# A change to a kernel

A Trainium2 kernel in Tile for eight cores. Each change is traced through the code before it is run; then its result is given, and at the end why.

## The inputs

From the reference program:

~~~python
D_MODEL = 1024
BATCH = 1
SEQ = 2048
DEPTH = 1
CHUNK = 64
CONV_CH = 512
CONV_HEADS = 8
CONV_WIDTH = 31
SSM_CH = 512
SSM_GROUP_CH = 16
SSM_GROUPS = SSM_CH // SSM_GROUP_CH
SSM_STATE = 64
D_MIX = CONV_CH + SSM_CH
D_IN = 2 * CONV_CH + SSM_CH
N_EXPERTS = 64
TOP_K = 8
N_ROUTE_GROUPS = 8
TOPK_ROUTE_GROUPS = 4
D_EXPERT = 256
ROUTED_SCALE = 2.5
MOE_BLOCK = 128
NORM_EPS = 1e-6
kernel_name = 'hymba_conformer_s5_moe_block'
_drawn_inputs = setup_float32
def setup_float32(seed: int = 0) -> dict:
    key = jax.random.key(0)
    ks = iter(jax.random.split(key, 40))
    f32 = jnp.float32
    def nrm(shape, scale):
        return jax.random.normal(next(ks), shape, f32) * scale
    def gain(shape):
        return 1.0 + nrm(shape, 0.05)
    L = DEPTH
    G, P, H = SSM_GROUPS, SSM_STATE, SSM_GROUP_CH
    inp = {}
    inp['x'] = nrm((BATCH, SEQ, D_MODEL), 1.0)
    inp['c'] = nrm((BATCH, D_MODEL), 1.0)
    inp['w_ada'] = nrm((L, D_MODEL, 6 * D_MODEL), D_MODEL ** -0.5)
    inp['b_ada'] = nrm((L, 6 * D_MODEL), 0.02)
    inp['g_pre_mix'] = gain((L, D_MODEL))
    inp['g_post_mix'] = gain((L, D_MODEL))
    inp['w_in'] = nrm((L, D_MODEL, D_IN), D_MODEL ** -0.5)
    inp['conv_w'] = nrm((L, CONV_WIDTH, 1, CONV_CH), CONV_WIDTH ** -0.5)
    inp['conv_b'] = nrm((L, CONV_CH), 0.02)
    inp['conv_ln_g'] = gain((L, CONV_CH))
    inp['conv_ln_b'] = nrm((L, CONV_CH), 0.02)
    inp['ssm_a_re'] = -0.5 + nrm((L, G, P), 0.01)
    inp['ssm_a_im'] = jnp.broadcast_to(jnp.pi * jnp.arange(P, dtype=f32), (L, G, P)) + nrm((L, G, P), 0.01)
    inp['ssm_log_dt'] = jax.random.uniform(next(ks), (L, G), f32, minval=math.log(0.001), maxval=math.log(0.1))
    inp['ssm_b_re'] = nrm((L, G, P, H), (2 * H) ** -0.5)
    inp['ssm_b_im'] = nrm((L, G, P, H), (2 * H) ** -0.5)
    inp['ssm_c_re'] = nrm((L, G, H, P), (2 * P) ** -0.5)
    inp['ssm_c_im'] = nrm((L, G, H, P), (2 * P) ** -0.5)
    inp['ssm_d'] = nrm((L, SSM_CH), 1.0)
    inp['ssm_w_glu'] = nrm((L, SSM_CH, SSM_CH), SSM_CH ** -0.5)
    inp['ssm_b_glu'] = nrm((L, SSM_CH), 0.02)
    inp['g_out_conv'] = gain((L, CONV_CH))
    inp['g_out_ssm'] = gain((L, SSM_CH))
    inp['w_out'] = nrm((L, D_MIX, D_MODEL), D_MIX ** -0.5)
    inp['g_pre_ffn'] = gain((L, D_MODEL))
    inp['g_post_ffn'] = gain((L, D_MODEL))
    inp['w_router'] = nrm((L, D_MODEL, N_EXPERTS), D_MODEL ** -0.5)
    inp['b_router'] = nrm((L, N_EXPERTS), 0.01)
    inp['we_gate'] = nrm((L, N_EXPERTS, D_MODEL, D_EXPERT), D_MODEL ** -0.5)
    inp['we_up'] = nrm((L, N_EXPERTS, D_MODEL, D_EXPERT), D_MODEL ** -0.5)
    inp['we_down'] = nrm((L, N_EXPERTS, D_EXPERT, D_MODEL), D_EXPERT ** -0.5)
    inp['ws_gate'] = nrm((L, D_MODEL, D_EXPERT), D_MODEL ** -0.5)
    inp['ws_up'] = nrm((L, D_MODEL, D_EXPERT), D_MODEL ** -0.5)
    inp['ws_down'] = nrm((L, D_EXPERT, D_MODEL), D_EXPERT ** -0.5)
    return inp
def setup_float32(seed=0):
    import zlib
    import numpy as np
    out = dict(_drawn_inputs(seed))
    spreads = {}
    factors = {'ssm_a_re': 5.791, 'ssm_b_glu': 2.85}
    for name, (base, spread) in spreads.items():
        noise = np.random.default_rng([zlib.crc32(name.encode()), seed]).standard_normal(out[name].shape)
        drawn = base * np.exp(spread * noise) if base else spread * noise
        out[name] = __import__('jax').numpy.asarray(drawn.astype(out[name].dtype))
    for name, factor in factors.items():
        out[name] = (out[name] * factor).astype(out[name].dtype)
    return out
def setup_inputs():
    return {k: jnp.asarray(v).astype(jnp.bfloat16) for k, v in setup_float32(0).items()}
~~~

## The kernel

This version passes the check below. Parts that the changes do not touch are left out, as marked.

~~~python
import math
import numpy as np
from concourse import bass, mybir
from concourse.libnrt import PhysicalAddress, get_dma_mask_from_physical, logical_to_physical_core_id
F32 = mybir.dt.float32
F16 = mybir.dt.float16
BF = mybir.dt.bfloat16
I32 = mybir.dt.int32
ACT = mybir.ActivationFunctionType
ALU = mybir.AluOpType
AX = mybir.AxisListType
ALL8 = [list(range(8))]
# ... lines 13 to 27 left out
class Mem:
    def __init__(self, pool, cap):
        self.pool, self.cap, self.used, self.slots, self.ph, self.n = pool, cap, [], {}, (0, 0), 0
        self.top = 0
    def place(self, size, ph):
        late = 94 * 1024
        lows = (0, late, 158 * 1024) if ph[1] < 0.5 else (158 * 1024, 142 * 1024, 126 * 1024, late, 0) if ph[1] < 1 else (late, 0) if ph[1] < 2 or ph[0] > 4 else (0,)
        off = next((s for s in (self.fit(size, ph, low) for low in lows) if s + size <= self.cap), None)
        assert off is not None, ("sbuf full", size, ph)
        self.used.append((off, size, ph))
        self.top = max(self.top, off + size)
        return off
    def fit(self, size, ph, off):
        for o, z, p in sorted(u for u in self.used if u[2][0] <= ph[1] and ph[0] <= u[2][1]):
            if o - off >= size:
# ... lines 43 to 45 left out
    def reserve(self, name, size, off, ph):
        self.slots[name] = ([off], size, [0])
        self.used.append((off, size, ph))
    def hold(self, name, size, ph, bufs=1):
        self.slots[name] = ([self.place(size, ph) for _ in range(bufs)], size, [0])
    def tile(self, shape, dt, name, ph=None, tag=None, bufs=1):
        size = int(np.prod(shape[1:])) * (4 if dt in (F32, I32) else 2)
        size = -(-size // 32) * 32
        ph = ph or self.ph
        key = tag or name
        if key not in self.slots:
            self.slots[key] = ([self.place(size, ph) for _ in range(bufs)], size, [0])
        offs, sz, cnt = self.slots[key]
        assert size <= sz, key
        off = offs[cnt[0] % len(offs)]
        cnt[0] += 1
        self.n += 1
        return self.pool.tile(shape, dt, name="%s_%d" % (name, self.n), offset=off)
class View:
    def __init__(self, mem):
        self.mem, self.ph = mem, (0, 2)
    def tile(self, shape, dt, name, ph=None, tag=None, bufs=1):
        return self.mem.tile(shape, dt, name, ph or self.ph, tag, bufs)
def make_consts(nc, pool):
# ... lines 70 to 84 left out
    c["last"] = nc.vector.tensor_copy(sel8[:], ident[0:8, 0:8].unsqueeze(2).to_broadcast([8, 8, 128]))
    md = np.ones((8, 128, 1), np.float32)
    md[0] = 0
    c["mask_d"] = nc.inline_tensor(md, name="halo_mask")
    c["rank_d"] = nc.inline_tensor(np.tile(np.arange(8, dtype=np.float32)[:, None, None], (1, 128, 1)), name="rank_col")
    c["sel8"] = sel8
    c.update(ones=ones, ident=ident, ident16=ident16, identb=identb, ones16=ones16, mean16=mean16)
    return c
def kernel(tc, ins, outs):
    nc = tc.nc
    pid = nc.partition_id()
    V, S, G, T = nc.vector, nc.scalar, nc.gpsimd, nc.tensor
    with tc.sbuf_pool(name="sb", bufs=1) as sb, \
            tc.psum_pool(name="ps", bufs=1) as ps, \
            tc.tile_pool(name="dr", bufs=1, space=bass.MemoryType.DRAM) as dr:
        keep = Mem(sb, 192 * 1024)
# ... lines 101 to 107 stand in the diff
            keep.hold(name, size, ph, bufs)
        C = make_consts(nc, keep)
        x2 = keep.tile([128, 2, 1024], F32, name="x2", ph=(2, 5))
        h2 = keep.tile([128, 2, 1024], F16, name="h2", ph=(2, 3.1))
        C["yacc"] = dr.tile([2176, 1024], BF, name="yacc")
        mixer(tc, nc, pid, ins, C, keep, ps, dr, x2, h2)
        moe(tc, nc, pid, ins, outs, C, keep, ps, dr, x2, h2)
def rsq(nc, out, ss, n, tmp, first=None):
    V = nc.vector
    t, u = tmp[:, 0], tmp[:, 1]
    (first or V).tensor_scalar(t, ss, 1.0 / n, EPS, op0=ALU.mult, op1=ALU.add)
    V.tensor_scalar(u.bitcast(I32), t.bitcast(I32), 1, None, op0=ALU.arith_shift_right)
    V.tensor_scalar(t, t, 0.5, None, op0=ALU.mult)
    V.tensor_scalar(out.bitcast(I32), u.bitcast(I32), -1.0, 1597463007.0, op0=ALU.mult, op1=ALU.add)
    for _ in range(2):
        V.tensor_tensor(u, out, out, op=ALU.mult)
        V.tensor_tensor(u, u, t, op=ALU.mult)
        V.scalar_tensor_tensor(out, u, 1.5, out, op0=ALU.subtract, op1=ALU.mult)
class After:
    def __init__(self, tc, eng, first):
        self.tc, self.eng, self.first = tc, eng, first
    def __getattr__(self, name):
        f = getattr(self.eng, name)
        def call(*args, **kw):
            r = f(*args, **kw)
            self.tc.add_manual_dep(r.ins, self.first.ins.name,
                                   mybir.DependencyInfo(mybir.DependencyClass.NoSync, mybir.DependencyReason.DATA), reason="order")
            return r
        return call
def mm(ps, name="mm"):
    return ps.tile([128, 512], F32, name=name, tag="mm", bufs=6)
def mm16(ps):
    return ps.tile([128, 1024], F16, name="mmh", tag="mm", bufs=6)
def load_perm(nc, t, src):
    for r in range(8):
        nc.sync.dma_start(t[16 * r:16 * r + 16, :], src[64 * r:64 * r + 64].rearrange("(g h) -> h g", h=16),
                            allow_slow_non_contiguous=True)
def mixer(tc, nc, pid, ins, C, keep, ps, dr, x2, h2):
    V, S, G, T = nc.vector, nc.scalar, nc.gpsimd, nc.tensor
    P = View(keep)
    P.ph = (0, 2)
    TWO_PI = 6.2831850
    MAGIC = 12582912.0
    id16, idb = C["ident16"], C["identb"]
# ... lines 152 to 192 left out
    C["rank"] = keep.tile([128, 1], F32, name="rank", ph=(0, 4))
    D(C["rank"][:], C["rank_d"][bass.ds(pid, 1), :, :].rearrange("a p o -> (a p) o"))
    D(vmask[:], C["mask_d"][bass.ds(pid, 1), :, :].rearrange("a p o -> (a p) o"))
    identE = P.tile([128, 128, 32], BF, name="identE", ph=(0, 1))
    ie = G.tensor_copy(identE[:], idb[:].unsqueeze(2).to_broadcast([128, 128, 32]))
    GE = After(tc, G, ie)
    pA = P.tile([8, 128], BF, name="pA", ph=(0, 1))
    for hf in range(2):
# ... lines 201 to 204 left out
    ptb = ps.tile([128, 1024], BF, name="ptb", tag="trb", bufs=2)
    for j in range(4):
        tl_ = T.transpose(ptb[:, 32 + 32 * j:63 + 32 * j], cw[:, 128 * j:128 * j + 128], idb[0:31, 0:31])
# ... lines 208 to 224 left out
    pta, ptc = mm(ps), mm(ps)
# ... lines 226 to 231 left out
    mall = keep.tile([8, 768], F32, name="mall", ph=(0, 1))
# ... lines 233 to 235 left out
    junk = P.tile([128, 1024], F16, name="junk")
    ss = P.tile([128, 4], F32, name="ss", ph=(0, 0.8))
    V.memset(ss[:], 1.0)
    S.activation(junk[:], x[:, 0, :], ACT.Square, accum_out=ss[:, 0:1])
    junk2 = P.tile([128, 1024], F16, name="junk2", ph=(0, 0.3))
    j2 = After(tc, V, C["last"]).scalar_tensor_tensor(junk2[:], x[:, 1, :], 1.0, x[:, 1, :], op0=ALU.mult, op1=ALU.mult, accum_out=ss[:, 1:2])
    S.activation(junk[0:32, :], xh[:], ACT.Square, accum_out=ss[0:32, 2:3])
# ... lines 243 to 245 left out
    xn = P.tile([128, 2, 1024], F16, name="xn", ph=(0, 0.8))
    xhn = P.tile([32, 1024], F16, name="xhn", ph=(0, 0.8))
    V.tensor_scalar(xn[:, 0, :], x[:, 0, :], rs[:, 0:1], None, op0=ALU.mult)
    V.tensor_scalar(xn[:, 1, :], x[:, 1, :], rs[:, 1:2], None, op0=ALU.mult)
    V.tensor_scalar(xhn[:], xh[:], rs[0:32, 2:3], None, op0=ALU.mult)
    px = []
    for k in range(8):
        if k % 3 == 0:
            pq = mm16(ps)
        px.append(pq[:, 288 * (k % 3):288 * (k % 3) + 288])
        for i in range(2):
            T.transpose(px[k][:, 128 * i:128 * i + 128], xn[:, i, 128 * k:128 * k + 128], id16[:])
        xl_ = T.transpose(px[k][:, 256:288], xhn[:, 128 * k:128 * k + 128], id16[0:32, 0:32])
# ... lines 259 to 262 left out
    ptb = ps.tile([128, 1024], BF, name="ptb", tag="trb", bufs=2)
    TD.transpose(ptb[:, 0:8], pA[:], idb[0:8, 0:8])
    TD.transpose(ptb[:, 8:12], ldtw[:], idb[0:4, 0:4])
# ... lines 266 to 273 left out
    for k in range(8):
        dst = wss[:, k, :, :].rearrange("p j (s h) -> p s j h", s=8)
        src = wins[:, k, :].rearrange("p (s j h) -> p s j h", s=8, j=4)
        if k % 2:
            wl = G.tensor_copy(dst, src)
        elif k % 4:
            S.copy(dst, src)
        else:
            VD.tensor_copy(dst, src)
    ptb = ps.tile([128, 1024], BF, name="ptb", tag="trb", bufs=2)
    T.transpose(ptb[:, 0:8], g1[:], idb[0:8, 0:8])
    T.transpose(ptb[:, 8:24], vec[:], idb[0:16, 0:16])
    g1c = P.tile([128, 8], F32, name="g1c", ph=(0, 0.8))
    V.tensor_copy(g1c[:], ptb[:, 0:8])
    vecs = keep.tile([128, 16], F32, name="vecs", ph=(0, 2))
# ... lines 289 to 300 left out
    ph = P.tile([128, 2, 4, 18], F32, name="ph", ph=(0, 0.9))
# ... lines 302 to 306 left out
    S.activation(ph[:], ph[:], ACT.Sin, scale=TWO_PI)
    mcol = keep.tile([128, 48], F32, name="mcol", ph=(0, 1))
    pt = ps.tile([128, 512], F32, name="pmc", tag="mm", bufs=6)
    for b in range(6):
        T.transpose(pt[:, b * 8:b * 8 + 8], mall[:, b * 128:b * 128 + 128], C["ident"][0:8, 0:8])
# ... lines 312 to 320 left out
    for k in range(8):
        src = px[k][:, 0:256].rearrange("p (i n) -> p i n", i=2)
        dst = hT[:, k, 32:288].rearrange("p (n i) -> p i n", i=2)
        if k % 2:
            S.activation(dst, src, ACT.Identity, bias=mcol[:, k:k + 1], scale=A1[:, k:k + 1])
            ha = S.activation(hT[:, k, 0:32], px[k][:, 256:288], ACT.Identity, bias=mcol[:, k:k + 1], scale=A1[:, k:k + 1])
        else:
            VH.tensor_scalar(dst, src, A1[:, k:k + 1], mcol[:, k:k + 1], op0=ALU.mult, op1=ALU.add)
# ... lines 329 to 344 left out
    VL.reciprocal(den[:], den[:])
# ... lines 346 to 381 left out
    for q in range(6):
        nc.sync.dma_start(C["yacc"][128 * q:128 * q + 128, :], zt[:])
    zs = P.tile([128, 4, 256], F16, name="zs", ph=(0.5, 1))
    for j in range(4):
        pt = mm(ps)
        for k in range(8):
            zl = T.matmul(pt[:, 0:256], wss[:, k, j, :], hT[:, k, 32:288], start=k == 0, stop=k == 7)
        zc = SL.copy(zs[:, j, :], pt[:, 0:256])
# ... lines 390 to 394 left out
    wo = P.tile([128, 8, 1024], BF, name="wo", ph=(0.5, 2))
# ... lines 396 to 404 left out
    gains = {}
    for gname in ("g_post_mix", "g_pre_ffn", "g_post_ffn"):
# ... lines 407 to 409 left out
        gains[gname] = gb
    G.tensor_copy(zt[0:1, 0:1], zall[0:1, 7, 3, 255:256])
    G.memset(zt[0:1, 0:1], 0.0)
    for q in range(6, 17):
        nc.sync.dma_start(C["yacc"][128 * q:128 * q + 128, :], zt[:])
    G.tensor_copy(wo[0:1, 0:8:4, 0:1], zall[0:1, 7, 3, 254:256].unsqueeze(2))
    nc.sync.dma_start(wo[:, 0:4, :], ins["w_out"][0, 0:512, :].rearrange("(k p) n -> p k n", p=128))
    for r in range(8):
        nc.sync.dma_start(wo[16 * r:16 * r + 16, 4:8, :],
                          ins["w_out"][0, 512 + 64 * r:576 + 64 * r, :].rearrange("(g h) n -> h g n", h=16))
    def conv_in(j, T, S):
        pg = mm(ps)
# ... lines 422 to 424 left out
        ta = S.activation(th[:], pg[:, 0:288], ACT.Tanh, scale=0.5)
        pv = mm(ps)
        for k in range(8):
            C["vin"] = T.matmul(pv[:, 0:288], wing[:, k, 128 * j:128 * j + 128], hT[:, k, :], start=k == 0, stop=k == 7)
# ... lines 429 to 433 left out
    pidle = mm(ps)
    TI = After(tc, T, C["vin"])
    for _ in range(8):
        TI.matmul(pidle[:], idb[:], wing[:, 0, 0:512], start=True, stop=True)
    ST = After(tc, S, ta)
    ptb = ps.tile([128, 1024], BF, name="ptb", tag="trb", bufs=2)
    T.transpose(ptb[:, 0:64], cin1[:], idb[0:64, 0:64])
    T.transpose(ptb[:, 64:128], cin2[:], idb[0:64, 0:64])
# ... lines 442 to 462 left out
    for nm, off in (("sin", 0.0), ("cos", 0.25)):
# ... lines 464 to 470 left out
        sl = ST.activation(t[:], t[:], ACT.Sin, scale=TWO_PI)
# ... lines 472 to 479 left out
    V.tensor_copy(Q[:, 112:128], id16[0:16, 0:16])
    Q8 = P.tile([16, 8, 16], BF, name="Q8", ph=(0, 1))
    V.tensor_copy(Q8[:], idb[0:16, 0:16].unsqueeze(1).to_broadcast([16, 8, 16]))
    dgs.append(diag(1, After(tc, G, r2l)))
    zv = zall[:].rearrange("h r g (c t) -> h t g r c", t=8)
    U = P.tile([128, 4, 256], F16, name="U", ph=(0.5, 1))
    for gp in range(2):
        pu = mm(ps)
# ... lines 488 to 490 left out
        ul = ST.copy(U[:, 2 * gp:2 * gp + 2, :].rearrange("p a b -> p (a b)"), pu[:])
    TU = After(tc, T, tu)
    pd = mm(ps)
# ... lines 494 to 498 left out
    pw = ps.tile([128, 1024], F16, name="ptr", tag="trb", bufs=2)
    for g in range(4):
        TU.transpose(pw[:, 128 * g:128 * g + 128], Vp[:, g, 0:8, :].rearrange("p a b -> p (a b)"), id16[:])
        TU.transpose(pw[:, 512 + 128 * g:640 + 128 * g], V2[:, g].rearrange("p a b -> p (a b)"), id16[:])
    S.copy(W1[:].rearrange("p a b -> p (a b)"), pw[:, 0:512])
    V.tensor_copy(W2[:].rearrange("p a b -> p (a b)"), pw[:, 512:1024])
    Tp = P.tile([128, 4, 128], F16, name="Tp", ph=(0.5, 1))
    ptp = mm(ps)
# ... lines 507 to 511 left out
    for g in range(4):
        V.scalar_tensor_tensor(Tp[:, g, :], C["ident"][:], dvec[:, g:g + 1], ptp[:, 128 * g:128 * g + 128], op0=ALU.mult, op1=ALU.add)
# ... lines 514 to 517 left out
    for gp in range(2):
        gs = slice(2 * gp, 2 * gp + 2)
        p1, p2 = mm(ps), mm(ps)
# ... lines 521 to 536 left out
    C["wdn"] = wdn
# ... lines 538 to 545 left out
    def conv(j, dg, T, units=()):
# ... lines 547 to 555 left out
        pt = mm(ps)
# ... lines 557 to 560 left out
        if VTAPS[j]:
            C["yc"] = V.scalar_tensor_tensor(yc[:, j, :], pt[:, 0:256], vecs[:, j:j + 1], acc[:], op0=ALU.add, op1=ALU.add)
# ... lines 563 to 568 left out
    mhl = P.tile([8, 768], F16, name="mhl", ph=(1, 2))
    SR.copy(mhl[:], mall[:])
    gT = P.tile([64, 8, 256], F16, name="gT", ph=(1, 1))
    for k in range(2):
        py = mm(ps)
# ... lines 574 to 581 left out
        pg = ps.tile([128, 1024], F16, name="ptr", tag="trb", bufs=2)
        for t in range(8):
            T.transpose(pg[0:64, 128 * t:128 * t + 128], Y[:, t].rearrange("c g h -> c (g h)"), id16[:])
        for hf in range(2):
            (S.copy if hf else V.tensor_copy)(gT[:, 4 * k + 2 * hf:4 * k + 2 * hf + 2, :].rearrange("p s (c t) -> p t s c", t=8),
                                              pg[0:64, :].rearrange("p (t s c) -> p t s c", t=8, s=4)[:, :, 2 * hf:2 * hf + 2, :])
    rows, units = {}, []
    def unit(t, gb, base, add1, hf):
        pt = mm(ps)
        o = base + 512 * hf
        done = 0
        while done < 512:
            r, f = divmod(o + done, 768)
            n = min(512 - done, 768 - f)
            T.matmul(pt[:, done:done + n], C["sel8"][:, r, :], mhl[:, f:f + n], start=True, stop=True)
            done += n
        sl = slice(512 * hf, 512 * hf + 512)
        if gb is not None:
            rt = P.tile([128, 512], F16, name="rt", ph=(1, 1), bufs=4)
            SR.activation(rt[:], pt[:], ACT.Copy, bias=add1)
            (After(tc, G, wl1) if base == 5120 else G).tensor_tensor(t[:, sl], rt[:], gb[:, sl], op=ALU.mult)
        else:
            SR.copy(t[:, sl], pt[:])
    for nm, base, gname, add1 in [("Gm", 2048, "g_post_mix", 0.0), ("A2", 4096, "g_pre_ffn", 1.0), ("B2", 3072, None, 0.0),
                                  ("Gf", 5120, "g_post_ffn", 0.0)]:
        rows[nm] = keep.tile([128, 1024], F16, name=nm, ph=(1, 5 if nm == "Gf" else 2))
        for hf in range(2):
            units.append((rows[nm], gains.get(gname), base, add1, hf))
    C.update(rows)
# ... lines 611 to 616 left out
        wl0 = fetch_down(range(4), gT[0:1, 7, 252:256].unsqueeze(2))
        col.wait_inc(col.sems[0], 16, acquire=[gB[:]])
    wl1 = fetch_down(range(4, 8), gB[0:1, 3, 252:256].unsqueeze(2))
    SR = After(tc, S, yl)
    for j in (1, 2):
        if j > 1:
            dgs.append(diag(j, VX))
        conv(j, dgs[j][0], After(tc, T, rl2), units)
    dgs.append(diag(3, VX))
    b = P.tile([128, 4, 256], F16, name="b", ph=(1, 2))
    bgh = P.tile([128, 4], F32, name="bgh", ph=(1, 2))
    V.tensor_scalar(bgh[:], bg[:], 0.5, None, op0=ALU.mult)
# ... lines 629 to 635 stand in the diff
        pt = mm(ps)
        for g in range(4):
            T.matmul(pt[:, 0:256], wgp[:, g, j, :], gB[:, g, :], start=g == 0, stop=g == 3)
        sg = P.tile([128, 256], F32, name="sg", ph=(1, 1), tag="sg", bufs=4)
        th = S.activation(sg[:], pt[:, 0:256], ACT.Tanh, scale=0.5, bias=bgh[:, j:j + 1])
        V.scalar_tensor_tensor(b[:, j, :], sg[:], 1.0, gB[:, j, :], op0=ALU.add, op1=ALU.mult)
    epsc = P.tile([128, 1], F32, name="epsc2", ph=(1, 2))
    V.memset(epsc[:], EPS)
    warm = P.tile([128, 1], F32, name="warm0", ph=(1, 1))
    S1 = After(tc, S, th)
    S1.activation(warm[:], epsc[:], ACT.Sqrt)
    conv(3, dgs[3][0], After(tc, T, rl2), units)
    bs = P.tile([128, 4, 256], F16, name="bs", ph=(1, 2))
    VD = After(tc, V, C["yc"])
# ... lines 650 to 653 left out
    def sums(t):
        pss = ps.tile([128, 8], F32, name="pss", tag="mm", bufs=6)
        for i in range(2):
            for j in range(4):
                T.matmul(pss[:, i:i + 1], split(t, j, i), C["ones16"][:, 0:1], start=j == 0, stop=j == 3)
        return pss
    def part(t, i, hf, w0, TT):
        po = mm(ps)
        for j in range(4):
            TT.matmul(po[:], split(t, j, i), wo[:, w0 + j, 512 * hf:512 * hf + 512], start=j == 0, stop=j == 3)
        return po
    pm = mm(ps)
    for j in range(4):
        T.matmul(pm[:, 0:256], C["mean16"][:], yc[:, j, :], start=j == 0, stop=j == 3)
    dd = P.tile([128, 4, 256], F32, name="dd", ph=(1, 1))
    for j in range(4):
        V.tensor_tensor(dd[:, j, :], yc[:, j, :], pm[:, 0:256], op=ALU.subtract)
    sq = P.tile([128, 4, 256], F16, name="sq", ph=(1, 1))
    for j in range(4):
        S.activation(sq[:, j, :], dd[:, j, :], ACT.Square)
    pss = sums(bsq)
    S1.activation(tq[:, 0, 2:4], pss[:, 0:2], ACT.Sqrt, scale=1.0 / 2048, bias=epsc[:])
    V.reciprocal(rab[:, 2:4], tq[:, 0, 2:4])
    def side(i, hf):
        po = part(bs, i, hf, 4, T)
# ... lines 679 to 684 stand in the diff
    sd = P.tile([128, 256], F32, name="sd", ph=(1, 1))
    rt_ = S1.activation(sd[:], pvv[:, 0:256], ACT.Sqrt, bias=epsc[:])
    S2 = After(tc, S, rt_)
    warm = P.tile([128, 1], F32, name="warm3", ph=(1, 1))
    S2.activation(warm[:], epsc[:], ACT.Silu)
    V.reciprocal(sd[:], sd[:])
    a = P.tile([128, 4, 256], F16, name="a", ph=(1, 2))
    asq = P.tile([128, 4, 256], F16, name="asq", ph=(1, 1))
    for j in range(4):
        dm = V.tensor_tensor(dd[:, j, :], dd[:, j, :], sd[:], op=ALU.mult)
        sl_ = S2.activation(a[:, j, :], dd[:, j, :], ACT.Silu, bias=vecs[:, 8 + j:9 + j], scale=vecs[:, 4 + j:5 + j])
    warm = P.tile([128, 1], F32, name="warm1", ph=(2, 2))
    SQ = After(tc, S, sl_)
    SQ.activation(warm[:], epsc[:], ACT.Sqrt)
# ... lines 699 to 706 left out
    SQ.activation(tq[:, 0, 0:2], pss[:, 0:2], ACT.Sqrt, scale=1.0 / 512, bias=epsc[:])
    V.reciprocal(rab[:, 0:2], tq[:, 0, 0:2])
# ... lines 709 to 714 left out
    C["fetch"] = fetch_gate_up
    wgu = P.tile([128, 8, 8, 512], BF, name="wgu", ph=(2, 4))
    C["wgu"] = wgu
    mark = gB[0:1, 3, 254:255]
    wsg = P.tile([128, 8, 512], BF, name="wsg", ph=(2, 3.1))
    wr = P.tile([128, 8, 64], BF, name="wr", ph=(2, 3.1))
    br = P.tile([128, 64], BF, name="br", ph=(2, 3.1))
    for t in (wr, wsg):
        G.tensor_copy(t[0:1, 0, 0:1], mark)
    G.tensor_copy(br[0:1, 0:1], mark)
    G.tensor_copy(wsg[0:1, 0, 256:257], mark)
    nc.sync.dma_start(wr[:], ins["w_router"][0].rearrange("(k p) n -> p k n", p=128))
    nc.sync.dma_start(br[:], ins["b_router"][0, :].partition_broadcast(128))
    nc.sync.dma_start(wsg[:, :, 0:256], ins["ws_gate"][0].rearrange("(k p) n -> p k n", p=128))
    nc.sync.dma_start(wsg[:, :, 256:512], ins["ws_up"][0].rearrange("(k p) n -> p k n", p=128))
# ... lines 730 to 765 stand in the diff
SPILL = 5
EARLY = 4
PIECES = {4: (0, 1), **{b: (b - 3,) for b in range(5, 19)}}
def moe_consts(nc, C, P, G):
    V = nc.vector
    iv = P.tile([128, 16], I32, name="iv", ph=(3, 3.9))
    tokT = P.tile([128, 16], F16, name="tokT", ph=(3, 3.9))
    G.iota(iv[:].rearrange("p (r i) -> p r i", i=2), pattern=[[256, 8], [1, 2]], base=1, channel_multiplier=2)
    G.tensor_copy(tokT[:], iv[:])
    io128 = P.tile([128, 128], F16, name="io128", ph=(3, 3.9))
    G.iota(io128[:], pattern=[[1, 128]], base=0, channel_multiplier=0, allow_small_or_imprecise_dtypes=True)
    ltab = P.tile([128, 128, 2], F16, name="ltab", ph=(3, 3.9))
    G.tensor_scalar(ltab[:], io128[:].unsqueeze(2).to_broadcast([128, 128, 2]), 1.0, None, op0=ALU.add)
    btab = P.tile([128, 16, 128], F16, name="btab", ph=(3, 3.9))
    G.tensor_copy(btab[:], io128[:, 0:16].unsqueeze(2).to_broadcast([128, 16, 128]))
    tri = P.tile([128, 128], F16, name="tri", ph=(3, 3.9))
    G.affine_select(out=tri[:], in_=C["ones16"][:], pattern=[[1, 128]], compare_op=ALU.is_gt, fill=0.0, base=0, channel_multiplier=-1)
    G.tensor_scalar(tri[:], tri[:], 1.0, None, op0=ALU.subtract)
    d0 = P.tile([128, 8, 16], F32, name="d0", ph=(3, 3.9))
    V.memset(d0[:], 1.0)
    V.memset(d0[:, :, 0:1], 0.0)
    one8 = P.tile([128, 8], F32, name="one8", ph=(3, 4))
    V.memset(one8[:], 1.0)
    jm = P.tile([128, 8], F32, name="jm", ph=(3, 3.9))
    G.memset(jm[:], 1.0)
    G.affine_select(out=jm[:], in_=jm[:], pattern=[[-16, 8]], compare_op=ALU.is_ge, fill=0.0, base=0, channel_multiplier=1)
    G.affine_select(out=jm[:], in_=jm[:], pattern=[[16, 8]], compare_op=ALU.is_ge, fill=0.0, base=15, channel_multiplier=-1)
    pidx = P.tile([128, 1], I32, name="pidx", ph=(3, 3.9))
    G.iota(pidx[:], pattern=[[0, 1]], base=0, channel_multiplier=1)
    io72 = P.tile([128, NB], F32, name="io72", ph=(3, 3.9))
    G.iota(io72[:], pattern=[[1, NB]], base=0, channel_multiplier=0, allow_small_or_imprecise_dtypes=True)
    lidx = P.tile([128, 1], F32, name="lidx", ph=(3, 4))
    G.iota(lidx[:], pattern=[[0, 1]], base=2048, channel_multiplier=1, allow_small_or_imprecise_dtypes=True)
    lane0 = P.tile([128, 1], F32, name="lane0", ph=(3, 4))
    G.iota(lane0[:], pattern=[[0, 1]], base=0, channel_multiplier=1, allow_small_or_imprecise_dtypes=True)
    return tokT, io128, ltab, btab, tri, d0, one8, jm, pidx, io72, lidx, lane0
def moe(tc, nc, pid, ins, outs, C, keep, ps, dr, x2, h2):
    V, S, G, T = nc.vector, nc.scalar, nc.gpsimd, nc.tensor
    P = View(keep)
    P.ph = (3, 4)
    id16, idf, idb = C["ident16"], C["ident"], C["identb"]
    yacc, wgu, wdn = C["yacc"], C["wgu"], C["wdn"]
    wsg, wr, br = C["wsg"], C["wr"], C["br"]
    hall = dr.tile([2048, 1024], F16, name="hall")
# ... lines 810 to 832 stand in the diff
    for f in range(2):
        pgs, pus = mm(ps), mm(ps)
        for k in range(8):
            T.matmul(pgs[:, 0:256], wsg[:, k, 128 * f:128 * f + 128], h2T[:, k, :], start=k == 0, stop=k == 7)
        for k in range(8):
            T.matmul(pus[:, 0:256], wsg[:, k, 256 + 128 * f:384 + 128 * f], h2T[:, k, :], start=k == 0, stop=k == 7)
        sils = P.tile([128, 256], F32, name="sils%d" % f, ph=(3, 3.2))
        SK.activation(sils[:], pgs[:, 0:256], ACT.Silu)
        shared.append((sils, pus))
    bia = P.tile([128, 2, 64], F32, name="bia", ph=(3, 3.1))
    V.tensor_tensor(bia[:], score[:], br[:].unsqueeze(1).to_broadcast([128, 2, 64]), op=ALU.add)
    mx = P.tile([128, 16, 8], F32, name="mx", ph=(3, 3.1))
    bf_ = bia[:].rearrange("p i e -> p (i e)")
# ... lines 846 to 860 left out
        V.match_replace(rep[:, i, :], top[:, i, :], bia[:, i, :], -3e38)
    V.tensor_tensor(rep[:], rep[:], bia[:], op=ALU.not_equal)
    ssum = P.tile([128, 4], F32, name="ssum", ph=(3, 3.1))
    for i in range(2):
        V.scalar_tensor_tensor(rep[:, i, :], score[:, i, :], 1.0, rep[:, i, :], op0=ALU.mult, op1=ALU.mult, accum_out=ssum[:, i:i + 1])
    V.tensor_scalar(ssum[:, 0:2], ssum[:, 0:2], 1e-20, None, op0=ALU.add)
    V.reciprocal(ssum[:, 2:4], ssum[:, 0:2])
    gate = P.tile([128, 2, 8, 8], F16, name="gate", ph=(3, 3.1))
    gT64 = P.tile([64, 2, 128], F16, name="gT64", ph=(3, 3.1))
    pg = ps.tile([128, 1024], F16, name="ptr", tag="trb", bufs=2)
    for i in range(2):
        gl_ = V.tensor_scalar(gate[:, i].rearrange("p q j -> p j q"), rep[:, i, :].rearrange("p (j q) -> p j q", j=8), ssum[:, 2 + i:3 + i], 2.5,
                        op0=ALU.mult, op1=ALU.mult)
# ... lines 874 to 879 stand in the diff
    hcol.__exit__(None, None, None)
    for f, (sils, pus) in enumerate(shared):
        After(tc, V, gl_).tensor_tensor(mTs[:, f, :], sils[:], pus[:, 0:256], op=ALU.mult)
    C["fetch"](range(4, 8), gall[0:1, 0, 0, 0:4].unsqueeze(2))
    VG = After(tc, V, gl_)
    VG.tensor_scalar(pidx[:], pidx[:], 15, None, op0=ALU.bitwise_and)
    bidx = P.tile([128, 1], F32, name="bidx", ph=(3, 3.9))
    VG.tensor_copy(bidx[:], pidx[:])
    pt = ps.tile([128, 1024], F16, name="ptr", tag="trb", bufs=2)
    for t in range(16):
        T.transpose(pt[:, 8 * t:8 * t + 8], gall[:, t // 2, t % 2, :], id16[0:8, 0:8])
    M = P.tile([128, 8, 16], F16, name="M", ph=(3, 3.9))
    V.tensor_scalar(M[:], pt[:, 0:128].rearrange("p (t j) -> p j t", j=8), 0.0, None, op0=ALU.is_gt)
    gt = P.tile([128, 8, 16], F16, name="gt", ph=(3, 3.9))
    V.tensor_copy(gt[:], pt[:, 0:128].rearrange("p (t j) -> p j t", j=8))
    pp = mm(ps)
    Mf = M[:].rearrange("p j t -> p (j t)")
    T.matmul(pp[:, 128:256], C["ones16"][:], Mf, start=True, stop=True)
    T.matmul(pp[:, 0:128], tri[:], Mf, start=True, stop=True)
    fj = lambda t: t[:].rearrange("p j t -> p (j t)")
    inc = P.tile([128, 8, 16], F32, name="inc", ph=(3, 3.9))
    V.tensor_tensor_scan(fj(inc), fj(d0), pp[:, 128:256], 0.0, op0=ALU.mult, op1=ALU.add)
# ... lines 902 to 915 left out
    G.tensor_copy(tokB[:], tokT[:].unsqueeze(1).to_broadcast([128, 8, 16]))
    b2 = V.tensor_tensor(B[:, 2], fj(bfl).unsqueeze(1).to_broadcast(sh), btab[:], op=ALU.is_equal)
# ... lines 918 to 920 left out
    ptab = mm(ps)
    sh4 = [128, 8, 128, 2]
    lane = lambda j: lf[:, j, :].rearrange("p (a c) -> p a c", c=2).unsqueeze(2).to_broadcast(sh4)
    lanes = ltab[:].unsqueeze(1).to_broadcast(sh4)
    As = {j: P.tile(sh4, F16, name="Ag%d" % j, ph=(3.2, 3.9)) for j in (6, 7)}
    G.tensor_tensor(As[7][:], lane(7), lanes, op=ALU.subtract)
    for t in range(16):
        S.activation(As[6][:, t // 2, :, t % 2], io128[:], ACT.Square, bias=nlf[:, t:t + 1])
    rl_ = S.activation(As[6][:], As[6][:], ACT.Relu, scale=-1.0, bias=1.0)
    After(tc, S, rl_).activation(As[7][:], As[7][:], ACT.Square)
    S.activation(As[7][:], As[7][:], ACT.Relu, scale=-1.0, bias=1.0)
# ... lines 932 to 948 left out
    V.tensor_tensor_scan(binc[:], one8[:], nb[:], 0.0, op0=ALU.mult, op1=ALU.add)
    bq = P.tile([128, 4], F32, name="bq", ph=(3, 3.9))
    jt = P.tile([128, 8], F32, name="jt", ph=(3, 3.9))
    V.scalar_tensor_tensor(jt[:], jm[:], 1.0, nb[:], op0=ALU.mult, op1=ALU.mult, accum_out=bq[:, 1:2])
    V.scalar_tensor_tensor(jt[:], jm[:], 1.0, binc[:], op0=ALU.mult, op1=ALU.mult, accum_out=bq[:, 2:3])
# ... lines 954 to 959 left out
    V.tensor_scalar(Sel[:], io72[:], bq[:, 2:3], None, op0=ALU.is_equal)
    tT = P.tile([128, 2, 128], F16, name="tT", ph=(3.2, 4))
    pt3 = ps.tile([128, 1024], F16, name="ptr", tag="trb", bufs=2)
    for v in range(2):
        T.transpose(pt3[:, 128 * v:128 * v + 128], tab[:, v].rearrange("p j b -> p (j b)"), id16[:])
    V.tensor_copy(tT[:].rearrange("p a b -> p (a b)"), pt3[:, 0:256])
    pf = mm(ps)
    for v in range(2):
        T.matmul(pf[:, OWN * v:OWN * v + OWN], tT[:, v, :], Sel[:, 0:OWN], start=True, stop=True)
    def slots(tok, gate, n, nm):
# ... lines 970 to 972 left out
        S.copy(gf[:], gate)
        sf = P.tile([128, 2, n], F32, name="sf" + nm)
        si = P.tile([128, 2, n], I32, name="si" + nm)
        V.tensor_scalar(sf[:, 0, :], tok, 0.5, lidx[:, 0:1], op0=ALU.is_lt, op1=ALU.mult)
# ... lines 977 to 985 left out
    for j in range(7):
        V.scalar_tensor_tensor(je[:], io72[0:1, 0:OWN], binc[0:1, j:j + 1], je[:], op0=ALU.is_ge, op1=ALU.add)
# ... lines 988 to 993 left out
    V.scalar_tensor_tensor(jt7[:, 0:7], binc[:, 0:7], lane0[:, 0:1], one8[:, 0:7], op0=ALU.is_le, op1=ALU.mult, accum_out=jr[:])
    V.scalar_tensor_tensor(brow[:, 256:257], jr[0:NB], 8.0, C["rank"][0:NB], op0=ALU.mult, op1=ALU.add)
# ... lines 996 to 999 left out
    P.ph = (4, 4.6)
# ... lines 1001 to 1004 left out
    def flip(xg):
        pq = ps.tile([128, 1024], F16, name="ptr", tag="trb", bufs=2)
        for k in range(8):
            T.transpose(pq[:, 128 * k:128 * k + 128], xg[:, 128 * k:128 * k + 128], id16[:])
        xT = P.tile([128, 1024], F16, name="xT", bufs=3)
        S.copy(xT[:, 0:512], pq[:, 0:512])
        V.tensor_copy(xT[:, 512:1024], pq[:, 512:1024])
# ... lines 1012 to 1015 left out
    def gate_up(xT, w, gate_ap):
        pgu = mm(ps)
# ... lines 1018 to 1024 left out
    def turn(m):
        pm = ps.tile([128, 1024], F16, name="ptr", tag="trb", bufs=2)
        for f in range(2):
            T.transpose(pm[:, 128 * f:128 * f + 128], m[:, 128 * f:128 * f + 128], id16[:])
# ... lines 1029 to 1032 left out
    def down(mT, w, ids_ap):
        ye = P.tile([128, 1024], BF, name="ye", bufs=3)
        for hf in range(2):
            po = mm(ps)
            for f in range(2):
                T.matmul(po[:], mT[:, 128 * f:128 * f + 128], w[1](f, hf), start=f == 0, stop=f == 1)
            ev = (S.copy, V.tensor_copy)[hf](ye[:, 512 * hf:512 * hf + 512], po[:])
            lastS.append(ev)
# ... lines 1041 to 1043 left out
    def share():
        pr = mm(ps)
        T.matmul(pr[0:NB, 0:256], Sel[:], tT[:].rearrange("p a b -> p (a b)"), start=True, stop=True)
        S.copy(brow[:, 0:256], pr[0:NB, 0:256])
# ... lines 1048 to 1052 left out
    def pick():
# ... lines 1054 to 1056 left out
        V.tensor_tensor_scan(cum[:], one8[0:32], sur[:], 0.0, op0=ALU.mult, op1=ALU.add)
# ... lines 1058 to 1060 left out
        V.scalar_tensor_tensor(g, lane0[0:32], 8.0, C["rank"][0:32], op0=ALU.mult, op1=ALU.add)
        V.scalar_tensor_tensor(t8[:], cum[:], g, one8[0:32], op0=ALU.is_le, op1=ALU.mult, accum_out=r)
        V.scalar_tensor_tensor(t8[:], cum[:], g, sur[:], op0=ALU.is_le, op1=ALU.mult, accum_out=lo)
        V.tensor_tensor(ok, g, cum[:, 7:8], op=ALU.is_lt)
        V.scalar_tensor_tensor(row, r, float(NB), g, op0=ALU.mult, op1=ALU.add)
        V.scalar_tensor_tensor(row, row, float(OWN - (NB - 1)), lo, op0=ALU.add, op1=ALU.subtract)
        V.tensor_tensor(row, row, ok, op=ALU.mult)
# ... lines 1068 to 1075 left out
    def spread(xr):
        pq = ps.tile([128, 1024], F16, name="ptr", tag="trb", bufs=2)
        T.transpose(pq[:, 0:32], xr[:, 0:128], id16[0:32, 0:32])
        T.transpose(pq[:, 32:64], xr[:, 128:256], id16[0:32, 0:32])
        T.transpose(pq[0:1, 64:96], xr[:, 256:257], id16[0:32, 0:32])
        eF = P.tile([1, 32], I32, name="eF")
        V.tensor_copy(eF[:], pq[0:1, 64:96])
        return slots(pq[:, 0:32], pq[:, 32:64], 32, "_all") + (eF,)
    def borrow(e, late=False, n=None):
        ph, nm = ((4.5, 4.6), "_late") if late else ((4, 4.6), "")
        wgs = P.tile([128, 8, 512], BF, name="wgs" + nm, ph=ph, bufs=SPILL - EARLY if late else EARLY)
        wds = [P.tile([128, 1, 1024], BF, name="wds" + nm, ph=ph, bufs=2 * (SPILL - EARLY if late else EARLY)) for _ in range(2)]
        src = lambda nm: ins[nm][0, bass.ds(e, 1), :, :].rearrange("a (k p) n -> p (a k) n", p=128)
        pieces = [[(wgs[:, :, 0:256], src("we_gate"))], [(wgs[:, :, 256:512], src("we_up"))], [(wds[f][:], src("we_down")[:, f:f + 1]) for f in range(2)]]
# ... lines 1090 to 1101 left out
    pidle = mm(ps)
    for _ in range(8):
        T.matmul(pidle[:], idb[:], wdn[:, 0, 0, 0:512], start=True, stop=True)
# ... lines 1105 to 1107 left out
    for b in range(BLOCKS):
        if b + 4 < BLOCKS:
            xg.append(gather(cols(b + 4)[0]))
# ... lines 1111 to 1114 left out
        if b + 2 < BLOCKS:
            xT.append(flip(xg[b + 2]))
        mT = turn(ml[b])
        if b + 1 < BLOCKS:
            ml.append(gate_up(xT[b + 1], weights(b + 1), cols(b + 1)[1]))
# ... lines 1120 to 1123 left out
        for n in PIECES.get(b, ()):
# ... lines 1125 to 1133 left out
            for dst, src in piece:
                GP.tensor_copy(dst[0:1, 0, 0:1], ml[b][0:1, 0:1])
                nc.sync.dma_start(dst, src)
    pidle = mm(ps)
    for _ in range(18):
        T.matmul(pidle[:], idb[:], wsd[:, 0, 0:512], start=True, stop=True)
    idF, flF, isF, eF = tabs["all"]
    (_, (kmax,)) = nc.values_load_multi_w_load_instructions(kmi[0:1, 0:1], min_val=0, max_val=32)
    with tc.For_i(SPILL, kmax) as b:
# ... lines 1143 to 1149 left out
        for dst, src in sum(todo, []):
            nc.sync.dma_start(dst, src)
        down(turn(gate_up(flip(gather(cidg[:])), w, cg[:, 0:1])), w, cids[:])
    P.ph = (5, 5)
# ... lines 1154 to 1156 left out
    st = P.tile([128, 4], F32, name="st5")
    rr = P.tile([128, 4], F32, name="rr5")
    epsc = P.tile([128, 1], F32, name="epsc")
    V.memset(epsc[:], EPS)
    warm = P.tile([128, 1], F32, name="warm5")
    After(tc, S, lastS[-2]).activation(warm[:], epsc[:], ACT.Sqrt)
    ov = outs[0][0].rearrange("(r p i) (h d) -> p i h r d", p=128, i=2, h=2)
    pys = [mm(ps) for _ in range(4)]
    for i in range(2):
        for hf in range(2):
            for f in range(2):
                T.matmul(pys[2 * i + hf][:], mTs[:, f, 128 * i:128 * i + 128], wsd[:, f, 512 * hf:512 * hf + 512], start=f == 0, stop=False)
    with tc.collective(replica_groups=ALL8, shared_outs=[ys[:], fin[:]], sems=8) as col:
# ... lines 1170 to 1174 left out
        for i in range(2):
# ... lines 1176 to 1178 left out
            for hf in range(2):
                col.wait_inc(col.sems[2 * i + hf], 16, acquire=[ys[:, i, hf]])
                for r in range(8):
                    T.matmul(py[hf][:], idb[:], ys[:, i, hf, r, :], start=False, stop=r == 7)
                S5.activation(jk[:], py[hf][:], ACT.Square, accum_out=st[:, 2 * i + hf:2 * i + hf + 1])
            for hf in range(2):
                if hf:
                    sm = V.tensor_tensor(rr[:, i:i + 1], st[:, 2 * i:2 * i + 1], st[:, 2 * i + 1:2 * i + 2], op=ALU.add)
                sl = slice(512 * hf, 512 * hf + 512)
                (After(tc, V, sm) if hf else V5).tensor_tensor(yt[:, sl], py[hf][:], C["Gf"][:, sl], op=ALU.mult)
            root = S.activation(rr[:, i:i + 1], rr[:, i:i + 1], ACT.Sqrt, scale=1.0 / 1024, bias=epsc[:])
            V.reciprocal(rr[:, 2 + i:3 + i], rr[:, i:i + 1])
            for hf in range(2):
                sl = slice(512 * hf, 512 * hf + 512)
                last = V.scalar_tensor_tensor(xo[:, i, sl], yt[:, sl], rr[:, 2 + i:3 + i], x2[:, i, sl], op0=ALU.mult, op1=ALU.add)
            V5, S5 = After(tc, V, last), After(tc, S, root)
# ... lines 1195 to 1206 left out
~~~

## The check

Each version is built for the chip and then run in the instruction-level simulator with its race detector on. The run must end, and the outputs must be finite and agree with the reference within bounds. A version can fail by a data race, a semaphore race, a deadlock, NaN or inf, wrong values, a read of memory that it has not written, or a refusal by the build. The simulator fills memory that was never written with NaN and refuses most reads of bytes that still belong to an earlier tile. Tile gives a tile its slot at its first write; tiles of one tag take their slots in the order in which the code first writes them, while other ready work may be reordered; a deadlock over slots is found when the kernel is built. The race detector takes semaphore waits and drains, with what follows from them, as order. Queue order serves between TensorE's matmuls and transposes, except in the row-tile case below; on another engine it does not order a compute instruction's write after an earlier compute instruction's read, whatever the distance. It also counts as data races, when nothing orders them, two engines on one PSUM bank and 32-partition quadrant, reads included; two matmuls from different row tiles of one tiling mode into one bank and quadrant; and two Pool instructions in which different Q7 cores both read or both write the same 16 partitions, the cores being counted from each operand's start partition. A wait on an engine's compute instruction covers its earlier compute instructions. Most reads of SBUF or PSUM bytes last written under another tensor's name are refused, padding included.

## Change 1, to the kernel above

~~~diff
--- before.py
+++ after.py
@@ -101,7 +101,7 @@
         keep.ph = (0, 9)
         keep.reserve("wgu", 65536, 94 * 1024, (2, 4))
         keep.reserve("wdn", 32768, 158 * 1024, (1, 4))
-        for name, size, ph, bufs in [("wo", 16384, (0.5, 2), 1), ("oo", 8192, (1, 2), 1), ("x2", 8192, (2, 5), 1), ("h2", 4096, (2, 3.1), 1),
+        for name, size, ph, bufs in [("wo", 16384, (0.5, 2), 1), ("oo", 8192, (1, 3.1), 1), ("x2", 8192, (2, 5), 1), ("h2", 4096, (2, 3.1), 1),
                                      ("wg", 4096, (0.5, 1), 1), ("wgp", 4096, (1, 1), 1), ("mhl", 1536, (1, 2), 1), ("Gf", 2048, (1, 5), 1),
                                      ("Gm", 2048, (1, 2), 1), ("A2", 2048, (1, 2), 1), ("B2", 2048, (1, 2), 1), ("gb", 2048, (0.5, 2), 3),
                                      ("gB", 2048, (1, 2), 1), ("a", 2048, (1, 2), 1), ("x", 4096, (0, 2), 1), ("junk", 2048, (0, 2), 1)]:
@@ -629,7 +629,7 @@
     gsf = P.tile([128, 4], F32, name="gsf", ph=(1, 2))
     V.tensor_scalar(gsf[:], gs_[:], 0.5, None, op0=ALU.mult)
     bsq = P.tile([128, 4, 256], F16, name="bsq", ph=(1, 1))
-    oo = P.tile([128, 2, 1024], F32, name="oo", ph=(2, 2))
+    oo = P.tile([128, 2, 1024], F32, name="oo", ph=(1, 3.1))
     tq = P.tile([128, 2, 4], F32, name="tq", ph=(1, 2))
     rab = P.tile([128, 4], F32, name="rab", ph=(1, 2))
     for j in range(4):
@@ -679,6 +679,18 @@
         sl = slice(512 * hf, 512 * hf + 512)
         S1.activation(oo[:, i, sl], po[:], ACT.Copy, scale=rab[:, 2 + i:3 + i])
     side(0, 0)
+    pmd = ps.tile([128, 24], F32, name="pmd", tag="mm", bufs=6)
+    for q, m0 in ((0, 32), (1, 24)):
+        for k in range(8):
+            r, f = divmod(m0 + k, 6)
+            T.matmul(pmd[:, 8 * q + k:8 * q + k + 1], mhl[:, 128 * f:128 * f + 128], id16[0:8, r:r + 1], start=True, stop=True)
+    for k in range(8):
+        T.matmul(pmd[:, 16 + k:17 + k], gains["g_pre_ffn"][0:1, 128 * k:128 * k + 128], idb[0:1, 0:1], start=True, stop=True)
+    modT = keep.tile([128, 2, 8], F32, name="modT", ph=(1, 3.1))
+    gpT = P.tile([128, 8], F32, name="gpT", ph=(1, 2))
+    S1.copy(gpT[:], pmd[:, 16:24])
+    S1.copy(modT[:, 1, :], pmd[:, 8:16])
+    V.scalar_tensor_tensor(modT[:, 0, :], pmd[:, 0:8], 1.0, gpT[:], op0=ALU.add, op1=ALU.mult)
     pvv = mm(ps)
     for j in range(4):
         T.matmul(pvv[:, 0:256], C["mean16"][:], sq[:, j, :], start=j == 0, stop=j == 3)
@@ -730,36 +742,46 @@
     C.update(wsg=wsg, wr=wr, br=br)
     fetch_gate_up(range(4), gB[0:1, 3, 252:256].unsqueeze(2))
     st = P.tile([128, 8], F32, name="st", ph=(2, 2))
-    ro = P.tile([128, 8], F32, name="ro", ph=(2, 2))
-    def norm(c):
-        V.tensor_tensor(st[:, c:c + 1], st[:, c:c + 1], st[:, c + 1:c + 2], op=ALU.add)
-        r = SQ.activation(st[:, c + 1:c + 2], st[:, c:c + 1], ACT.Sqrt, scale=1.0 / 1024, bias=epsc[:])
-        V.reciprocal(ro[:, c:c + 1], st[:, c + 1:c + 2])
-        return ro[:, c:c + 1], r
+    ro = P.tile([128, 4], F32, name="ro", ph=(2, 2))
+    ogm = P.tile([128, 2, 1024], F32, name="ogm", ph=(2, 2))
+    xn = oo[:].bitcast(F16)
     halves = [(hf, slice(512 * hf, 512 * hf + 512)) for hf in range(2)]
-    rn = []
+    seq = [None]
+    def VS(name, *args, **kw):
+        r = getattr(After(tc, V, seq[0]) if seq[0] is not None else V, name)(*args, **kw)
+        seq[0] = r
+        return r
+    def ssq(t, c):
+        SQ.activation(junk[:], t, ACT.Square, accum_out=st[:, c:c + 1])
+        return SQ.activation(st[:, 4 + c:5 + c], st[:, c:c + 1], ACT.Sqrt, scale=1.0 / 1024, bias=epsc[:])
     for i in range(2):
         pas = [part(a, i, hf, 0, T) for hf in range(2)]
         for hf, sl in halves:
-            V.scalar_tensor_tensor(oo[:, i, sl], pas[hf][:], rab[:, i:i + 1], oo[:, i, sl], op0=ALU.mult, op1=ALU.add)
-            SQ.activation(junk[:, sl], oo[:, i, sl], ACT.Square, accum_out=st[:, 4 * i + hf:4 * i + hf + 1])
-            (V if i and hf else G).tensor_tensor(oo[:, i, sl], oo[:, i, sl], rows["Gm"][:, sl], op=ALU.mult)
-        rn.append(norm(4 * i)[0])
-    rn2 = []
+            VS("scalar_tensor_tensor", oo[:, i, sl], pas[hf][:], rab[:, i:i + 1], oo[:, i, sl], op0=ALU.mult, op1=ALU.add)
+        ssq(oo[:, i, :], i)
+        for hf, sl in halves:
+            og = ogm[:, i, sl]
+            if hf and not i:
+                VS("tensor_tensor", og, oo[:, i, sl], rows["Gm"][:, sl], op=ALU.mult)
+            else:
+                C["pool"] = G.tensor_tensor(og, oo[:, i, sl], rows["Gm"][:, sl], op=ALU.mult)
     for i in range(2):
+        VS("reciprocal", ro[:, i:i + 1], st[:, 4 + i:5 + i])
         for hf, sl in halves:
-            V.scalar_tensor_tensor(x2[:, i, sl], oo[:, i, sl], rn[i], x[:, i, sl], op0=ALU.mult, op1=ALU.add)
-            SQ.activation(junk[:, sl], x2[:, i, sl], ACT.Square, accum_out=st[:, 4 * i + 2 + hf:4 * i + 3 + hf])
-            r = (V if hf else G).tensor_tensor(oo[:, i, sl], x2[:, i, sl], rows["A2"][:, sl], op=ALU.mult)
-            if not hf:
-                C["pool"] = r
-        r, last = norm(4 * i + 2)
-        rn2.append(r)
+            VS("scalar_tensor_tensor", x2[:, i, sl], ogm[:, i, sl], ro[:, i:i + 1], x[:, i, sl], op0=ALU.mult, op1=ALU.add)
+        last = ssq(x2[:, i, :], 2 + i)
     for i in range(2):
+        VS("reciprocal", ro[:, 2 + i:3 + i], st[:, 6 + i:7 + i])
         for hf, sl in halves:
-            V.scalar_tensor_tensor(h2[:, i, sl], oo[:, i, sl], rn2[i], rows["B2"][:, sl], op0=ALU.mult, op1=ALU.add)
+            VS("tensor_scalar", xn[:, i, sl], x2[:, i, sl], ro[:, 2 + i:3 + i], None, op0=ALU.mult)
+        if i == 0:
+            for fn, t in (("mult", "A2"), ("add", "B2")):
+                src = xn if t == "A2" else h2
+                G.tensor_tensor(h2[:, 0, 0:512], src[:, 0, 0:512], rows[t][:, 0:512], op=getattr(ALU, fn))
+                VS("tensor_tensor", h2[:, 0, 512:1024], src[:, 0, 512:1024], rows[t][:, 512:1024], op=getattr(ALU, fn))
     warm = P.tile([128, 1], F32, name="warm2", ph=(2, 2))
     After(tc, S, last).activation(warm[:], epsc[:], ACT.Sigmoid)
+    C.update(xn=xn, modT=modT)
 VTAPS = (0, 0, 6, 14)
 NB = 80
 OWN = 16
@@ -810,23 +832,38 @@
     gall = P.tile([8, 8, 2, 128], F16, name="gall", ph=(2, 3.9))
     hcol = tc.collective(replica_groups=ALL8, shared_outs=[hall[:], gall[:]], sems=3)
     col = hcol.__enter__()
-    for i in range(2):
+    def send(i):
         col.remote_dma_broadcast_einops(hall[:].rearrange("(r i) d -> r i d", i=2)[:, i, :], h2[:, i, :],
                                          remote_sem=col.sems[i], repeat="R p f -> S (R p) f")
-    tokT, io128, ltab, btab, tri, d0, one8, jm, pidx, io72, lidx, lane0 = moe_consts(nc, C, P, After(tc, G, C["pool"]))
+    send(0)
+    xn, modT = C["xn"], C["modT"]
     h2T = P.tile([128, 8, 256], F16, name="h2T", ph=(3, 3.1))
-    for k in range(8):
-        pq = ps.tile([128, 1024], F16, name="ptr", tag="trb", bufs=2)
-        for i in range(2):
-            T.transpose(pq[:, 128 * i:128 * i + 128], h2[:, i, 128 * k:128 * k + 128], id16[:])
-        (S.copy if k % 2 else V.tensor_copy)(h2T[:, k, :], pq[:, 0:256])
-    pl = mm(ps)
+    pqs = [ps.tile([128, 1024], F16, name="ptr", tag="trb", bufs=2) for _ in range(2)]
     for i in range(2):
         for k in range(8):
-            T.matmul(pl[:, 64 * i:64 * i + 64], h2T[:, k, 128 * i:128 * i + 128], wr[:, k, :], start=k == 0, stop=k == 7)
+            o = 256 * (k % 4) + 128 * i
+            T.transpose(pqs[k // 4][:, o:o + 128], xn[:, i, 128 * k:128 * k + 128], id16[:])
+    for k in range(8):
+        o = 256 * (k % 4)
+        if k % 2:
+            S.activation(h2T[:, k, :], pqs[k // 4][:, o:o + 256], ACT.Identity, scale=modT[:, 0, k:k + 1], bias=modT[:, 1, k:k + 1])
+        else:
+            ev = V.tensor_scalar(h2T[:, k, :], pqs[k // 4][:, o:o + 256], modT[:, 0, k:k + 1], modT[:, 1, k:k + 1], op0=ALU.mult, op1=ALU.add)
+    VE = After(tc, V, ev)
+    for fn, t in (("mult", "A2"), ("add", "B2")):
+        src = xn if t == "A2" else h2
+        tk = G.tensor_tensor(h2[:, 1, 0:512], src[:, 1, 0:512], C[t][:, 0:512], op=getattr(ALU, fn))
+        VE.tensor_tensor(h2[:, 1, 512:1024], src[:, 1, 512:1024], C[t][:, 512:1024], op=getattr(ALU, fn))
+    C["pool"] = tk
+    tokT, io128, ltab, btab, tri, d0, one8, jm, pidx, io72, lidx, lane0 = moe_consts(nc, C, P, After(tc, G, tk))
+    pls = [ps.tile([128, 64], F32, name="pl", tag="mm", bufs=6) for _ in range(2)]
+    for k in range(8):
+        for i in range(2):
+            T.matmul(pls[i][:], h2T[:, k, 128 * i:128 * i + 128], wr[:, k, :], start=k == 0, stop=k == 7)
     R3 = lambda t: t[:].rearrange("p i (g e) -> p (i g) e", g=8)
     score = P.tile([128, 2, 64], F32, name="score", ph=(3, 3.1))
-    sg = S.activation(score[:].rearrange("p i e -> p (i e)"), pl[:, 0:128], ACT.Sigmoid)
+    for i in range(2):
+        sg = S.activation(score[:, i, :], pls[i][:], ACT.Sigmoid)
     SK = After(tc, S, sg)
     mTs = P.tile([128, 2, 256], F16, name="mTs", ph=(3, 5))
     shared = []
@@ -874,6 +911,7 @@
         T.transpose(pg[0:64, 128 * i:128 * i + 128], gate[:, i].rearrange("p q j -> p (q j)"), id16[:])
     S.copy(gT64[:].rearrange("p i t -> p (i t)"), pg[0:64, 0:256])
     col.remote_dma_broadcast_einops(gall[:], gT64[:], remote_sem=col.sems[2], rearrange="R (S j) i t -> S j R i t")
+    send(1)
     col.wait_inc(col.sems[2], 16, acquire=[gall[:]])
     for i in range(2):
         col.wait_inc(col.sems[i], 16, acquire=[hall[:].rearrange("(r i) d -> r i d", i=2)[:, i, :]])
~~~

### Trace

1. Hunks in order.
 - Hold list: `oo` lives (1, 3.1) instead of (1, 2).
 - `oo` tile: the same phase; size is unchanged at 2·1024·4 = 8192.
 - After `side(0, 0)`: new PSUM tile `pmd` (tag `mm`, 6 bufs), new SBUF tiles `modT` (64 bytes) and `gpT` (32 bytes).
 - Norm block: new `ogm` (8192 bytes, phase (2, 2)), `xn` as an F16 view of `oo`, V operations chained by `VS`, and only h2 row 0 finished here.
 - MoE head: `send(0)` alone, transposes from `xn` into two `trb` tiles, scaled evacuation to `h2T`, h2 row 1 finished here, two `pl` tiles.
 - After the gall broadcast: `send(1)`.

2. Does moving `oo` disturb the placement? Both phases take `lows = (0,)`. Holds in order: wo 0..16384, oo 16384..24576, x2 ..32768, h2 ..36864; wg and wgp go to 94 KiB up; mhl ..38400, Gf ..40448, Gm ..42496, A2 ..44544, B2 ..46592, gb three times ..52736, gB ..54784, a ..56832, x ..60928, junk ..62976. Old `oo` (1, 2) already met x2 at phase 2, so these offsets stand.

3. Does `ogm` fit? It may not use 94..190 KiB, which is reserved. Known at phase 2 are 62976 for holds, about 4 KiB of constants whose lines are partly omitted, b and bs at 4096, wsg 8192, wr 1024 and br 128: near 80.5 thousand bytes. With ogm 8192 and gall 4096 the sum is about 92.8 thousand of 96256. This is within 5 KiB, but other phase-2 tiles sit in omitted lines, so the sum cannot be completed. It is a residual risk, not a finding.

4. Does `pmd` index the right modulation values? For q=0, `divmod(32 + k, 6)` gives (5,2) at k=0, (6,0) at k=4 and (6,3) at k=7. Flat index 5·768+256 = 4096 is A2's base, and k=7 gives 4992 = 4096+896. For q=1, 24 gives (4,0), flat 3072, B2's base. `mhl[:, 128 * f:...]` as lhsT [8,128] against `id16[0:8, r:r+1]` yields a column holding row r. The gain columns use row 0 of the broadcast gain, K=1. The formula `(pmd + 1) * gpT` equals A2's `add1=1.0` times g_pre_ffn.

5. Do 24 `start=True` matmuls in one bank damage one another? The PSUM page says `first_mm` clears bits, not data, over the bank. Each column is one complete matmul, so nothing accumulates later. All contractions start at partition 0, so no second row tile appears. ScalarE and VectorE both read `pmd`; `gpT` makes the V instruction follow the first S copy, and the second S copy shares its bank with the V read, a pair that Tile orders within one tensor.

6. Is `xn = oo[:].bitcast(F16)` sound? The passing `rsq` writes `out.bitcast(I32)` and reads `out`, so a view keeps its tensor's name. Here the element narrows, giving [128, 2, 2048]; columns 0..1023 of row i occupy the first 2048 bytes of that row. All bytes read as xn are written by `VS("tensor_scalar", xn[:, i, sl], ...)`. The Trainium skill does not say how the builder treats a narrowing view. Its writes overlay oo columns 0..511, whose earlier readers are the Square and the Gm products; these are accesses to one tile, ordered by Tile.

7. Is the norm arithmetic equal? For i=0, `ssq(oo[:, 0, :], 0)` fills st column 0, Sqrt column 4, reciprocal ro column 0. The sum is taken before Gm, as before. The x2 sums take columns 2 and 3, roots 6 and 7, reciprocals 2 and 3: all inside 8 and 4. Each ssq covers the whole row of 1024, so adding halves is no longer needed. Every half of ogm is written: G, V for row 0, G, G for row 1. The outputs are F32 accumulators.

8. Can the `VS` chain close a cycle? Each V instruction depends on its predecessor in code, and its data come from earlier S, G or T instructions. `pas` for i=1 needs mm slots whose users precede it. All edges point back.

9. h2 row 0: G takes columns 0..511, V takes 512..1023; mult from xn, then add in place with B2. Exact overlap, F16, disjoint halves. Row 1 does likewise in `moe` with `C["A2"]` and `C["B2"]`, set by `C.update(rows)`.

10. But A2 and B2 are declared (1, 2), and are now read in phase 3. Does a phase-3 tile take their bytes first? Before that loop, `moe` makes gall, phase (2, 3.9), which conflicts with A2 and so avoids it, and h2T (3, 3.1), 4096 bytes. For h2T wo's range is free at phase 3: it lands at 0..4096, or lower in 0..16384 at worst, clear of 42496..46592. This matters because `VE` puts the A2 reads behind the h2T evacuation; an overlap would have made a slot cycle. `moe_consts`, about 6 KiB, comes after the reads in the code and fits from 4096 on below 16384. Later tiles that reach A2 merely await its release.

11. Transposes: k=0, i=0 writes pqs[0] 0..127; k=3, i=1 writes 896..1023; k=4 begins pqs[1] at 0. Each is 2048 bytes, one bank; two `trb` slots suffice, since both are freed by the evacuations. All transposes precede all evacuations in code, and S and V on one bank are serialised as in step 5. Scale and bias are [128,1] F32 from SBUF; feature 128k+p matches modT[p, :, k]. xn and modT persist to 3.1, as h2T needs.

12. `pls`: two banks, each with its own group, started at k=0. With pgs and pus twice that is exactly six mm slots; the pls tiles free after Sigmoid, pgs after Silu, so `pp` gets a slot. Both rows of score are written before `bia`.

13. Semaphores: sems[0] for row 0, sems[1] for row 1, sems[2] for gall, one broadcast each. `send(1)` precedes every `wait_inc` in code, so no core waits before having sent all three. h2 row 1 is written before it, and its tile is released only after the send. The hall reads wait on both sems.

14. Precision: xn is rounded to F16 before scaling, one extra rounding over the old path, and h2 rows round once more after mult. Errors stay near 2^-11, so slight routing changes are possible but comparable to the former ones.

15. Weighing: no certain fault was found. The riskiest new access is the phase-3 read of `C["A2"]` and `C["B2"]`, closed by h2T's placement from `lows = (0,)` in wo's old bytes and by `moe_consts` standing after the reads. Residual doubts are the space for `ogm` and the narrowing view, both able only to make the build refuse. The forecast is that it will pass.

Verdict before the run: it passes the check (chance of passing: 77 in 100).

### Result

The version passed the check.

## Why change 1 passed

A near version deadlocked:

~~~text
concourse.bass_interp.DeadlockException: Deadlock detected!
Tile xn_175_1309 (needed by I-1353, InstTensorScalarPtr from kernel.py::132) is waiting for a slot of tag 'offset=190944 bytes=4096 bufs=1 align_bytes=32' of pool 'sb' (bufs=1); live tiles on the bytes of that tag's free slots: wdn_122_849.
If tiles on the same bytes must be live at the same time, give one of them other bytes, for example with offset= or a larger ring window.
Core 0, ins I-1354, InstTensorScalarPtr from kernel.py::132 deadlocked waiting for instruction I-1353, InstTensorScalarPtr from kernel.py::132 to start in instruction I-1354
[cut]
~~~

From that version to this one:

~~~diff
--- before.py
+++ after.py
@@ -102,5 +102,5 @@
         keep.reserve("wgu", 65536, 94 * 1024, (2, 4))
         keep.reserve("wdn", 32768, 158 * 1024, (1, 4))
-        for name, size, ph, bufs in [("wo", 16384, (0.5, 2), 1), ("oo", 8192, (1, 2), 1), ("x2", 8192, (2, 5), 1), ("h2", 4096, (2, 3.1), 1),
+        for name, size, ph, bufs in [("wo", 16384, (0.5, 2), 1), ("oo", 8192, (1, 3.1), 1), ("x2", 8192, (2, 5), 1), ("h2", 4096, (2, 3.1), 1),
                                      ("wg", 4096, (0.5, 1), 1), ("wgp", 4096, (1, 1), 1), ("mhl", 1536, (1, 2), 1), ("Gf", 2048, (1, 5), 1),
                                      ("Gm", 2048, (1, 2), 1), ("A2", 2048, (1, 2), 1), ("B2", 2048, (1, 2), 1), ("gb", 2048, (0.5, 2), 3),
@@ -630,5 +630,5 @@
     V.tensor_scalar(gsf[:], gs_[:], 0.5, None, op0=ALU.mult)
     bsq = P.tile([128, 4, 256], F16, name="bsq", ph=(1, 1))
-    oo = P.tile([128, 2, 1024], F32, name="oo", ph=(2, 2))
+    oo = P.tile([128, 2, 1024], F32, name="oo", ph=(1, 3.1))
     tq = P.tile([128, 2, 4], F32, name="tq", ph=(1, 2))
     rab = P.tile([128, 4], F32, name="rab", ph=(1, 2))
@@ -745,5 +745,5 @@
     ro = P.tile([128, 4], F32, name="ro", ph=(2, 2))
     ogm = P.tile([128, 2, 1024], F32, name="ogm", ph=(2, 2))
-    xn = keep.tile([128, 2, 1024], F16, name="xn", ph=(2, 3.1))
+    xn = oo[:].bitcast(F16)
     halves = [(hf, slice(512 * hf, 512 * hf + 512)) for hf in range(2)]
     seq = [None]
~~~

The easiest place to break is where `xn` gets its bytes. `Mem.tile` looks a name up first: `if key not in self.slots`.

The mixer already makes an `xn` of 4096 bytes with `ph=(0, 0.8)`, for which `place` starts at 158 KiB. The near version's `keep.tile(..., name="xn", ph=(2, 3.1))` fell back on that slot. The message gives it: `offset=190944 bytes=4096`, bytes 190944 to 195040. `keep.reserve("wdn", 32768, 158 * 1024, (1, 4))` covers 161792 to 194560, so 3616 bytes are shared. `wdn` is live then, and its readers in `moe` come after the routing that needs `xn`. I-1353, a tensor_scalar waiting for the slot, could never start. This rule comes from the code; the message names both tiles.

`xn = oo[:].bitcast(F16)` asks for no slot. What the view would do with the old hold is not run.

On a chip. No chip run of this version is shown, and a pass in the simulator leaves that open.

The trace in hindsight. The forecast was right, though the trace did not name the closest danger: it never noticed that an earlier tile is called `xn`. Steps 2 and 6 come nearest, with the longer hold of `oo` and the view of its bytes. Step 13 is false in "precedes every `wait_inc` in code": the mixer's `col.wait_inc(col.sems[0], 16, acquire=[gB[:]])` stands earlier; the claim holds only for the hall collective. Its "no core waits" also misreads a call that by default holds no engine and delays users of the acquired buffers. The recounts in steps 2, 4, 10 and 12 hold, 6208 bytes for `moe_consts` among them. Step 3 rested on left-out lines and step 6 on unstated view handling; the pass settles both for this build. Step 15 claims too much in "both able only to make the build refuse": a view handled otherwise than step 6 reads it could also have given wrong values.

To carry over. When a tile is added or replaced under an allocator keyed by name, search for an earlier tile of that name and check whose bytes its slot covers at the new phase. When a view replaces the tile, check that the owner's hold lasts to the view's last read.
